# A change to a kernel

A Trainium2 kernel in Tile for eight cores. Each change is traced through the code before it is run; then its result is given, and at the end why.

## The inputs

From the reference program:

~~~python
D_MODEL = 1024
BATCH = 1
SEQ = 1024
DEPTH = 1
N_META = 16
GRID_W = 64
EPS = 1e-6
MLA_HEADS = 8
MLA_NOPE = 128
MLA_ROPE = 64
MLA_V = 128
MLA_Q_RANK = 256
MLA_KV_RANK = 256
MLA_WIDTH = MLA_HEADS * MLA_V
ROPE_BASE = 10000.0
Q_BLOCK = 128
NA_HEADS = 16
NA_HEAD_DIM = 64
NA_WIDTH = NA_HEADS * NA_HEAD_DIM
NA_WIN_R = 8
NA_WIN_C = 16
D_INNER = MLA_WIDTH + NA_WIDTH
IN_SIZES = (MLA_Q_RANK, MLA_KV_RANK, MLA_ROPE, MLA_WIDTH, NA_WIDTH, NA_WIDTH, NA_WIDTH, NA_WIDTH)
D_IN_PROJ = sum(IN_SIZES)
kernel_name = "hybrid_mla_neighbourhood_attention_encoder_layer"
_drawn_inputs = setup_float32
def setup_float32(seed: int = 0) -> dict:
    key = jax.random.key(0)
    ks = jax.random.split(key, 20)
    f32 = jnp.float32
    def nrm(k, shape, scale):
        return jax.random.normal(k, shape, f32) * scale
    def gain(k, shape):
        return 1.0 + 0.05 * jax.random.normal(k, shape, f32)
    return {
        "x": jax.random.normal(ks[0], (BATCH, SEQ, D_MODEL), f32),
        "meta_tokens": nrm(ks[1], (N_META, D_MODEL), 1.0),
        "norm_w": gain(ks[2], (DEPTH, D_MODEL)),
        "w_in": nrm(ks[3], (DEPTH, D_MODEL, D_IN_PROJ), D_MODEL ** -0.5),
        "q_lat_norm_w": gain(ks[4], (DEPTH, MLA_Q_RANK)),
        "kv_lat_norm_w": gain(ks[5], (DEPTH, MLA_KV_RANK)),
        "w_uq": nrm(ks[6], (DEPTH, MLA_Q_RANK, MLA_HEADS * (MLA_NOPE + MLA_ROPE)), MLA_Q_RANK ** -0.5),
        "w_ukv": nrm(ks[7], (DEPTH, MLA_KV_RANK, MLA_HEADS * (MLA_NOPE + MLA_V)), MLA_KV_RANK ** -0.5),
        "mla_qn_w": gain(ks[8], (DEPTH, MLA_NOPE)),
        "mla_qpe_w": gain(ks[9], (DEPTH, MLA_ROPE)),
        "mla_kn_w": gain(ks[10], (DEPTH, MLA_NOPE)),
        "mla_kpe_w": gain(ks[11], (DEPTH, MLA_ROPE)),
        "na_q_norm_w": gain(ks[12], (DEPTH, NA_HEAD_DIM)),
        "na_k_norm_w": gain(ks[13], (DEPTH, NA_HEAD_DIM)),
        "na_rel_bias": nrm(ks[14], (DEPTH, NA_HEADS, 2 * NA_WIN_R - 1, 2 * NA_WIN_C - 1), 0.5),
        "na_meta_bias": nrm(ks[15], (DEPTH, NA_HEADS, N_META), 0.5),
        "w_out": nrm(ks[16], (DEPTH, D_INNER, D_MODEL), D_INNER ** -0.5),
    }
def setup_float32(seed=0):
    import zlib
    import numpy as np
    out = dict(_drawn_inputs(seed))
    spreads = {}
    factors = {'norm_w': 7.907,
     'q_lat_norm_w': 8.0,
     'kv_lat_norm_w': 8.0,
     'mla_qn_w': 8.0,
     'mla_qpe_w': 8.0,
     'mla_kn_w': 8.0,
     'mla_kpe_w': 8.0,
     'na_q_norm_w': 8.0,
     'na_k_norm_w': 8.0,
     'na_meta_bias': 5.907}
    for name, (base, spread) in spreads.items():
        noise = np.random.default_rng([zlib.crc32(name.encode()), seed]).standard_normal(out[name].shape)
        drawn = base * np.exp(spread * noise) if base else spread * noise
        out[name] = jnp.asarray(drawn.astype(out[name].dtype))
    for name, factor in factors.items():
        out[name] = (out[name] * factor).astype(out[name].dtype)
    return out
def setup_inputs():
    return {k: jnp.asarray(v).astype(jnp.bfloat16) for k, v in setup_float32(0).items()}
~~~

## The kernel

This version passes the check below. Parts that the changes do not touch are left out, as marked.

~~~python
import numpy as np
import ml_dtypes
import concourse.bass as bass
from concourse import mybir
from concourse import replica_groups as RG
from contextlib import ExitStack
ALU = mybir.AluOpType
AF = mybir.ActivationFunctionType
AX = mybir.AxisListType
BF = mybir.dt.bfloat16
FH = mybir.dt.float16
F32 = mybir.dt.float32
EPS = 1e-6
ALL = [list(range(8))]
# ... lines 15 to 23 left out
def _tables():
# ... lines 25 to 29 left out
    ident = np.eye(128)
# ... lines 31 to 42 left out
    rope_m = np.zeros((128, 128), np.float32)
    rope_m[0:16] = rope[0:16]
    const = np.concatenate([b(ident), ident.astype(np.float16).view(ml_dtypes.bfloat16), b(mask), b(anti_p),
                            rope_m.view(ml_dtypes.bfloat16)], 1)
    return rope, np.ascontiguousarray(const).view(np.float32)
def kernel(tc, ins, outs):
    nc = tc.nc
    w_in, w_out = ins["w_in"], ins["w_out"]
    out = outs[0]
    rope_np, const_np = _tables()
    rope_d = nc.inline_tensor(rope_np, name="rope_tab")
    const_d = nc.inline_tensor(const_np, name="const_tab")
    sdma, gdma, adma = nc.sync.dma_start, nc.gpsimd.dma_start, nc.scalar.dma_start
    pid_s = nc.sync.partition_id()
    def bcast(src, n):
        return bass.AP(tensor=src.tensor, offset=src.offset, ap=[[0, 128], [1, n]])
    def row(src):
        return src.rearrange("(a b) -> a b", a=1)
# ... lines 61 to 66 stand in the diff
        def T(shape, dt, name):
            return cp.tile(shape, dt, name=name)
        def S(shape=(128, 512)):
            return sp_.tile(list(shape), F32, name="s")
        def O(shape):
            return op_.tile(list(shape), F32, name="o")
        def TP(dt):
            return tpp.tile([128, 8, 128], dt, name="tp")
        def after(first, then):
            tc.add_manual_dep(then.ins, first.ins.name,
                              mybir.DependencyInfo(mybir.DependencyClass.Sync, mybir.DependencyReason.DATA))
        E = mybir.EngineType
        manual = tc.manual_schedule(engines={E.PE, E.DVE, E.Activation, E.Pool, E.SP})
        manual.__enter__()
        x_own = T([128, 1024], BF, "x_own")
        sdma(out=x_own[:], in_=ins["x"][0])
        const_f = T([128, 384], F32, "const")
        adma(out=const_f[:], in_=const_d[:])
        const = const_f[:].bitcast(BF)
        ident = const[:, 0:128]
        identh = const[:, 128:256].bitcast(FH)
        mask = const[:, 256:320]
        anti = const[0:64, 320:512]
        rope_m = const[0:16, 512:768].bitcast(F32).unsqueeze(1)
        nw8 = T([8, 128], BF, "nw8")
        sdma(out=nw8[:], in_=ins["norm_w"][0].rearrange("(k p) -> k p", p=128))
        wl = T([128, 8, 576], BF, "wl")
        w_v = w_in[0].rearrange("(k p) c -> p k c", p=128)
        sdma(out=wl[:, 0:4, :], in_=w_v[:, 0:4, 0:576])
        vst = T([8, 128], BF, "vst")
        rst = T([30, 64], BF, "rst")
        nc.vector.memset(rst[:], 0.0)
        rel_v = ins["na_rel_bias"][0].rearrange("h r c -> (h r) c")
# ... lines 100 to 102 left out
        sdma(out=vst[0:2, :], in_=ins["q_lat_norm_w"][0].rearrange("(k p) -> k p", p=128))
        sdma(out=vst[2:4, :], in_=ins["kv_lat_norm_w"][0].rearrange("(k p) -> k p", p=128))
        rope_own = T([128, 1, 128], F32, "rope_own")
        sdma(out=rope_own[:, 0, :], in_=rope_d[bass.ds(pid_s * 128 + 16, 128), :])
        xm = T([16, 1024], BF, "xm")
        adma(out=xm[:], in_=ins["meta_tokens"][:])
        mb = T([128, 2, 16], BF, "mb")
        sdma(out=mb[:].rearrange("p a b -> p (a b)"), in_=bcast(ins["na_meta_bias"][0].rearrange("a b -> (a b)"), 32))
        wn = T([128, 8, 640], BF, "wn")
        offs = [1600, 2624, 3648, 576, 4672]
        for g in range(3):
            sdma(out=wn[:, :, g * 128:(g + 1) * 128], in_=w_v[:, :, bass.ds(pid_s * 128 + offs[g], 128)])
        wuq = T([128, 2, 192], BF, "wuq")
        wukv = T([128, 2, 256], BF, "wukv")
        rope_q = T([128, 8, 128], F32, "rope_q")
        late0 = [sdma(out=wuq[:], in_=ins["w_uq"][0].rearrange("(k p) c -> p k c", p=128)),
                 sdma(out=wukv[:], in_=ins["w_ukv"][0].rearrange("(k p) c -> p k c", p=128))]
        late1 = []
        for g in range(3, 5):
            late1.append(sdma(out=wn[:, :, g * 128:(g + 1) * 128], in_=w_v[:, :, bass.ds(pid_s * 128 + offs[g], 128)]))
        late1.append(sdma(out=rope_q[:], in_=rope_d[16:1040, :].rearrange("(t p) c -> p t c", p=128)))
        wo = T([128, 16, 1024], BF, "wo")
        wo_v = w_out[0].rearrange("(k p) c -> p k c", p=128)
        late2 = []
        for k in (0, 4, 8, 12):
            late2.append(sdma(out=wo[:, k:k + 4, :], in_=wo_v[:, k:k + 4, :]))
        gdma(out=vst[4:5, :], in_=row(ins["mla_qn_w"][0]))
        gdma(out=vst[5:6, :], in_=row(ins["mla_kn_w"][0]))
        for i, nm_ in ((6, "na_q_norm_w"), (7, "na_k_norm_w")):
            w_ = ins[nm_][0]
            gdma(out=vst[i:i + 1, :].rearrange("a (b c) -> a b c", b=2),
                 in_=bass.AP(tensor=w_.tensor, offset=w_.offset, ap=[[64, 1], [0, 2], [1, 64]]))
        pew = T([128, 2, 64], BF, "pew")
        gdma(out=pew[:, 1, :], in_=bcast(ins["mla_kpe_w"][0], 64))
        gdma(out=pew[:, 0, :], in_=bcast(ins["mla_qpe_w"][0], 64))
        mhalf = T([128, 16], F32, "mhalf")
        nc.vector.memset(mhalf[:], -0.5)
        NP = 4
        PNI = [T([128, 640], BF, f"pni{i}") for i in range(NP)]
        PNE = [T([128, 640], BF, f"pne{i}") for i in range(NP)]
        PM = [T([128, 1152], BF, f"pm{i}") for i in range(2)]
        Vm = T([128, 9, 129], BF, "Vm")
        qpe = T([128, 8, 128], FH, "qpe")
        rrel = T([64, 2, 16], BF, "rrel")
        lw = T([128, 5], F32, "lw")
        kTz = T([128, 2, 1040], FH, "kTz")
        Vna = T([128, 8, 2, 65], BF, "Vna")
        Vx = T([128, 5, 2, 65], BF, "Vx")
        gs = T([128, 8, 256], F32, "gs")
        qkn = T([128, 9, 256], FH, "qkn")
        jkn = [T([128, 4, 65], F32, f"jkn{i}") for i in range(2)]
        jkm = [T([128, 3, 129], F32, f"jkm{i}") for i in range(2)]
# ... lines 155 to 176 left out
        def eps_pow(dst, src, n, p=128):
# ... lines 178 to 180 left out
        sndh = T([128, 8, 128], FH, "sndh")
        hT = T([128, 8, 8, 128], FH, "hT")
        hm = T([128, 8, 16], FH, "hm")
# ... lines 184 to 210 left out
        h_ = h_norm(x_own[:], 128, ssq)
# ... lines 212 to 214 left out
        every = T([128, 8, 5, 128], FH, "every")
        msn = T([128, 5, 16], FH, "msn")
        with tc.collective(replica_groups=ALL, shared_outs=[hT[:], every[:]], sems=2) as cc:
            inc = cc.remote_dma_broadcast_einops(hT[:], sndh[:], remote_sem=cc.sems[0], repeat="R p a f -> S p R a f")
            cc.wait_inc(cc.sems[0], inc, acquire=[hT[:]])
# ... lines 220 to 224 left out
            wq2 = T([128, 2], F32, "wq2")
            nc.vector.tensor_scalar(wq2[:, 0:1], vec[:, 4:5], vec[:, 5:6], 128 * 192 ** -0.5, ALU.mult, ALU.mult)
            nc.vector.tensor_scalar(wq2[:, 1:2], vec[:, 6:7], vec[:, 7:8], 8.0, ALU.mult, ALU.mult)
            pewf = T([128, 2, 64], F32, "pewf")
            nc.vector.tensor_scalar(pewf[:, 0, :], pew[:, 0, :], 8 * 192 ** -0.5, None, ALU.mult)
            nc.vector.tensor_copy(pewf[:, 1, :], pew[:, 1, :])
            def rope_w(dst, tab, w, n):
                p = tab.shape[0]
                nc.vector.tensor_tensor(dst[:, :, 0:64], tab[:, :, 0:64], w.unsqueeze(1).to_broadcast([p, n, 64]), op=ALU.mult)
                nc.vector.tensor_tensor(dst[:, :, 64:96], tab[:, :, 64:96],
                                        w[:, 32:64].unsqueeze(1).to_broadcast([p, n, 32]), op=ALU.mult)
                nc.vector.tensor_tensor(dst[:, :, 96:128], tab[:, :, 96:128],
                                        w[:, 0:32].unsqueeze(1).to_broadcast([p, n, 32]), op=ALU.mult)
            def rope_apply(dst, src, tab, p, n):
                t1 = cp.tile([128, n, 64], F32, name=f"rope1_{n}", tag=f"rope1_{n}")
                t2 = cp.tile([128, n, 64], F32, name=f"rope2_{n}", tag=f"rope2_{n}")
                nc.vector.tensor_tensor(t1[0:p], src, tab[:, :, 0:64], op=ALU.mult)
                nc.vector.tensor_tensor(t2[0:p, :, 0:32], src[:, :, 32:64], tab[:, :, 64:96], op=ALU.mult)
                nc.vector.tensor_tensor(t2[0:p, :, 32:64], src[:, :, 0:32], tab[:, :, 96:128], op=ALU.mult)
                nc.vector.tensor_tensor(dst, t1[0:p], t2[0:p], op=ALU.add)
            rope_w(rope_own[:], rope_own[:], pewf[:, 1, :], 1)
            rmw = T([16, 1, 128], F32, "rmw")
            rope_w(rmw[:], rope_m, pewf[0:16, 1, :], 1)
            def lat_mm(lhs, p, with_q):
                pb = S()
                pk = O([128, 64])
                c0 = 0 if with_q else 256
                for k in range(8):
                    nc.tensor.matmul(pb[0:p, c0:512], lhsT=lhs[:, k, :], rhs=wl[:, k, c0:512], start=k == 0, stop=k == 7)
                    nc.tensor.matmul(pk[0:p], lhsT=lhs[:, k, :], rhs=wl[:, k, 512:576], start=k == 0, stop=k == 7)
                return pb, pk
            def lat_stats(pb, pk, p, with_q):
                ms = T([128, 3], F32, f"lat_ms{p}")
                tot = T([128, 3], F32, f"lat_tot{p}")
                jk = wk.tile([128, 256], F32, name="jk256")
                i0 = 0 if with_q else 1
                for i, (src, n) in enumerate([(pb[0:p, 0:256], 256), (pb[0:p, 256:512], 256), (pk[0:p], 64)]):
                    if i >= i0:
                        sq = nc.scalar.activation(jk[0:p, 0:n], src, AF.Square, scale=n ** -0.5, accum_out=ms[0:p, i:i + 1])
                eps_pow(tot[0:p, i0:3], ms[0:p, i0:3], 3 - i0, p)
                return tot, sq
            def lat_norm(pb, pk, tot, p, ropetab, with_q):
                ln = T([128, 640], FH, f"lat_n{p}")
                nc.vector.memset(ln[0:p, 576:640], 0.0)
                nc.scalar.activation(ln[0:p, 256:512], pb[0:p, 256:512], AF.Copy, scale=tot[0:p, 1:2])
                kp = T([128, 1, 64], F32, f"kp{p}")
                nc.vector.tensor_scalar(kp[0:p, 0, :], pk[0:p], tot[0:p, 2:3], None, ALU.mult)
                if with_q:
                    nc.vector.tensor_scalar(ln[0:p, 0:256], pb[0:p, 0:256], tot[0:p, 0:1], None, ALU.mult)
                rope_apply(ln[0:p, 512:576].unsqueeze(1), kp[0:p], ropetab, p, 1)
                return ln
            def lat_tr(ln, p, dst, with_q):
                tp = TP(FH)
                b0 = 0 if with_q else 2
                for i in range(b0, 5):
                    nc.tensor.transpose(tp[:, i, 0:p], ln[0:p, i * 128:(i + 1) * 128], identh[0:p, 0:p])
                return nc.vector.tensor_tensor(dst[:, b0:5, :], tp[:, b0:5, 0:p],
                                               lw[:, b0:5].unsqueeze(2).to_broadcast([128, 5 - b0, p]), op=ALU.mult)
            X = T([128, 32, 64], BF, "X")
            def toep_mm(q):
                pb = S([128, 16, 32])
                for kc in range(16):
                    o = 63 - (q * 16 + kc)
                    nc.tensor.matmul(pb[:, kc, :], lhsT=anti[:, o:o + 128], rhs=rrel[:].rearrange("p a b -> p (a b)"), start=True, stop=True)
                return pb
            def toep_ev(q, pb):
                nc.vector.tensor_tensor(X[:, :, q * 16:(q + 1) * 16].rearrange("p a k -> p k a"), pb[:],
                                        mask[:, q * 16:(q + 1) * 16].unsqueeze(2).to_broadcast([128, 16, 32]), op=ALU.add)
            pb, pk = lat_mm(sndh, 128, True)
            late_memsets()
            hm_ = h_norm(xm[:], 16, ssqm)
            tpb = [toep_mm(0), toep_mm(1)]
            tot, sq = lat_stats(pb, pk, 128, True)
            for d in late0:
                after(sq, d)
            toep_ev(0, tpb[0])
            ln = lat_norm(pb, pk, tot, 128, rope_own[:], True)
            toep_ev(1, tpb[1])
            h_transpose(hm_, 16, hm)
            ev = lat_tr(ln, 128, snd, True)
            for d in late1:
                after(ev, d)
            inc = cc.remote_dma_broadcast_einops(every[:], snd[:], remote_sem=cc.sems[1], repeat="R p a f -> S p R a f")
            cc.wait_inc(cc.sems[1], inc, acquire=[every[:]])
        tpb = [toep_mm(2), toep_mm(3)]
        toep_ev(2, tpb[0])
        toep_ev(3, tpb[1])
        pb, pk = lat_mm(hm, 16, False)
# ... lines 313 to 319 stand in the diff
            nc.gpsimd.tensor_copy(XI[:, hh, 0:576], Xf[:, hh, 3 * 64:12 * 64])
            nc.gpsimd.tensor_copy(XI[:, hh, 576:592], mb[:, hh, :])
# ... lines 322 to 564 stand in the diff
                dst = RG.logical_to_physical_core_id(base, 0)
# ... lines 566 to 574 stand in the diff
~~~

## The check

Each version is built for the chip and then run in the instruction-level simulator with its race detector on. The run must end, and the outputs must be finite and agree with the reference within bounds. A version can fail by a data race, a semaphore race, a deadlock, NaN or inf, wrong values, a read of memory that it has not written, or a refusal by the build. The simulator fills memory that was never written with NaN and refuses most reads of bytes that still belong to an earlier tile. Tile gives a tile its slot at its first write; tiles of one tag take their slots in the order in which the code first writes them, while other ready work may be reordered; a deadlock over slots is found when the kernel is built.

## Change 1, to the kernel above

~~~diff
--- before.py
+++ after.py
@@ -61,6 +61,7 @@
     with ExitStack() as st:
         cp = st.enter_context(tc.sbuf_pool(name="const", bufs=1))
         wk = st.enter_context(tc.sbuf_pool(name="work", bufs=3))
+        sm = st.enter_context(tc.sbuf_pool(name="small", bufs=8))
         sp_ = st.enter_context(tc.psum_pool(name="s", bufs=4))
         tpp = st.enter_context(tc.psum_pool(name="tp", bufs=2))
         op_ = st.enter_context(tc.psum_pool(name="op", bufs=2))
@@ -313,7 +314,6 @@
         tot, sq = lat_stats(pb, pk, 16, False)
         ln = lat_norm(pb, pk, tot, 16, rmw[:], False)
         lat_tr(ln, 16, msn, False)
-        manual.__exit__(None, None, None)
         Xf = X[:].rearrange("p (h i) k -> p h (i k)", h=2)
         XI = T([128, 2, 592], BF, "XI")
         for hh in range(2):
@@ -322,243 +322,329 @@
             nc.gpsimd.memset(XI[0:64, hh, 512:576], -30000.0)
             nc.gpsimd.memset(XI[64:128, hh, 0:64], -30000.0)
         qT = T([128, 1024], FH, "qT")
-        def qk_norm(pb, p, jk, dst):
-            nc.scalar.activation(jk[0:p, :, 0:64], pb.rearrange("p (a b) -> p a b", b=64), AF.Square)
-            ms = wk.tile([128, 4], F32, name="ms4")
-            nc.vector.tensor_reduce(ms[0:p], jk[0:p], AX.X, ALU.add)
-            r = wk.tile([128, 4], F32, name="r4")
-            nc.gpsimd.tensor_tensor(r[0:p], ms[0:p], mhalf[0:p, 0:4], op=ALU.pow)
-            nc.vector.tensor_tensor(dst.rearrange("p (a b) -> p a b", b=64), pb.rearrange("p (a b) -> p a b", b=64),
-                                    r[0:p].unsqueeze(2).to_broadcast([p, 4, 64]), op=ALU.mult)
-        pb = S()
-        for k in range(8):
-            nc.tensor.matmul(pb[0:16, 0:384], lhsT=hm[:, k, :], rhs=wn[:, k, 0:384], start=k == 0, stop=k == 7)
-        qk_norm(pb[0:16, 0:256], 16, jkn[1], qkn[0:16, 8, :])
-        vm_src = pb[0:16, 256:384].rearrange("p (h d) -> p h d", h=2)
-        nc.scalar.copy(Vx[0:16, 4, :, 0:64], vm_src)
-        for i in range(4):
-            nc.scalar.copy(Vx[64:80, i, :, 0:64], vm_src)
-        tp = TP(FH)
-        nc.tensor.transpose(tp[:, 0, 0:16], qkn[0:16, 8, 128:256], identh[0:16, 0:16])
-        nc.vector.tensor_copy(kTz[0:64, 0, 1024:1040], tp[0:64, 0, 0:16])
-        nc.vector.tensor_copy(kTz[64:128, 1, 1024:1040], tp[64:128, 0, 0:16])
-        def in_qkv(t):
-            pb = S()
-            for k in range(8):
-                nc.tensor.matmul(pb[:, 0:384], lhsT=hT[:, t, k, :], rhs=wn[:, k, 0:384], start=k == 0, stop=k == 7)
-            qk_norm(pb[:, 0:256], 128, jkn[t % 2], qkn[:, t, :])
-            nc.scalar.copy(Vna[:, t, :, 0:64], pb[:, 256:384].rearrange("p (h d) -> p h d", h=2))
-            if t >= 4:
-                nc.gpsimd.tensor_copy(Vx[0:64, t - 4, :, :], Vna[0:64, t, :, :])
-            if t % 4 == 3:
-                tp = TP(FH)
-                for i in range(4):
-                    nc.tensor.transpose(tp[:, i, :], qkn[:, t - 3 + i, 0:128], identh)
-                    nc.tensor.transpose(tp[:, 4 + i, :], qkn[:, t - 3 + i, 128:256], identh)
-                sl = slice((t - 3) * 128, (t + 1) * 128)
-                nc.vector.tensor_scalar(qT[:, sl], tp[:, 0:4, :].rearrange("p a b -> p (a b)"), wq2[:, 1:2], None, ALU.mult)
-                nc.vector.tensor_copy(kTz[0:64, 0, sl], tp[0:64, 4:8, :].rearrange("p a b -> p (a b)"))
-                nc.scalar.copy(kTz[64:128, 1, sl], tp[64:128, 4:8, :].rearrange("p a b -> p (a b)"))
-        def in_g(t):
-            pg = O([128, 256])
-            for k in range(8):
-                nc.tensor.matmul(pg[:], lhsT=hT[:, t, k, :], rhs=wn[:, k, 384:640], start=k == 0, stop=k == 7)
-            th = wk.tile([128, 256], F32, name="th")
-            nc.scalar.activation(th[:], pg[:], AF.Tanh, scale=0.5)
-            return nc.vector.scalar_tensor_tensor(gs[:, t, :], th[:], 1.0, pg[:], ALU.add, ALU.mult)
         qnT = T([128, 1024], FH, "qnT")
         qpT = T([128, 1024], FH, "qpT")
         knT = T([128, 1040], FH, "knT")
         mq = T([128, 9, 2, 128], FH, "mq")
         qpr = T([128, 8, 64], F32, "qpr")
-        def up_proj(t):
-            p = 128 if t < 8 else 16
-            src = every[:, t] if t < 8 else msn
-            jk = jkm[t % 2]
-            pb = S([128, 448])
-            if t < 8:
+        yT = [sndh[:].bitcast(BF), h_[:].bitcast(BF).rearrange("p (a b) -> p a b", b=128)]
+        yr = [T([128, 8, 128], BF, f"yr{i}") for i in range(2)]
+        smx = T([128, 8, 16], F32, "smx")
+        nmx = T([128, 8], F32, "nmx")
+        vmeta = T([16, 2, 64], BF, "vmeta")
+        EDGE = {0: 7, 1: 5, 6: 3, 7: 1}
+        cnt = {"i": 0, "e": 0, "m": 0}
+        flat = lambda ap: ap.rearrange("p a b -> p (a b)")
+        class Unit:
+            def a(self): pass
+            def b0(self): pass
+            def b1(self): pass
+            def c(self): pass
+            def dp(self): pass
+            def dv(self): pass
+            def e(self): pass
+            def f(self): pass
+        class InQKV(Unit):
+            def __init__(self, t):
+                self.t, self.p = t, (128 if t < 8 else 16)
+            def a(self):
+                self.pb = S()
+                for k in range(8):
+                    l = hT[:, self.t, k, :] if self.t < 8 else hm[:, k, :]
+                    nc.tensor.matmul(self.pb[0:self.p, 0:384], lhsT=l, rhs=wn[:, k, 0:384], start=k == 0, stop=k == 7)
+            def c(self):
+                t, p, pb = self.t, self.p, self.pb
+                jk = jkn[t % 2]
+                nc.scalar.activation(jk[0:p, :, 0:64], pb[0:p, 0:256].rearrange("p (a b) -> p a b", b=64), AF.Square)
+                v = pb[0:p, 256:384].rearrange("p (h d) -> p h d", h=2)
+                nc.scalar.copy(Vna[:, t, :, 0:64] if t < 8 else vmeta[:], v)
+                ms = sm.tile([128, 4], F32, name="ms4")
+                nc.vector.tensor_reduce(ms[0:p], jk[0:p], AX.X, ALU.add)
+                self.r = sm.tile([128, 4], F32, name="r4")
+                nc.gpsimd.tensor_tensor(self.r[0:p], ms[0:p], mhalf[0:p, 0:4], op=ALU.pow)
+                if t == 8:
+                    for i in range(4):
+                        nc.gpsimd.tensor_copy(Vx[64:80, i, :, 0:64], vmeta[:])
+                    nc.gpsimd.tensor_copy(Vx[0:16, 4, :, 0:64], vmeta[:])
+                elif t >= 4:
+                    nc.gpsimd.tensor_copy(Vx[0:64, t - 4, :, :], Vna[0:64, t, :, :])
+            def dv(self):
+                t, p = self.t, self.p
+                nc.vector.tensor_tensor(qkn[0:p, t, :].rearrange("p (a b) -> p a b", b=64),
+                                        self.pb[0:p, 0:256].rearrange("p (a b) -> p a b", b=64),
+                                        self.r[0:p].unsqueeze(2).to_broadcast([p, 4, 64]), op=ALU.mult)
+        class InG(Unit):
+            def __init__(self, t):
+                self.t = t
+            def a(self):
+                self.pg = O([128, 256])
+                for k in range(8):
+                    nc.tensor.matmul(self.pg[:], lhsT=hT[:, self.t, k, :], rhs=wn[:, k, 384:640], start=k == 0, stop=k == 7)
+            def c(self):
+                th = wk.tile([128, 256], F32, name="th")
+                nc.scalar.activation(th[:], self.pg[:], AF.Tanh, scale=0.5)
+                nc.vector.scalar_tensor_tensor(gs[:, self.t, :], th[:], 1.0, self.pg[:], ALU.add, ALU.mult)
+        class QKT(Unit):
+            def __init__(self, g):
+                self.g = g
+            def a(self):
+                self.tp = TP(FH)
+                if self.g == 2:
+                    nc.tensor.transpose(self.tp[:, 0, 0:16], qkn[0:16, 8, 128:256], identh[0:16, 0:16])
+                    return
+                for i in range(4):
+                    nc.tensor.transpose(self.tp[:, i, :], qkn[:, self.g * 4 + i, 0:128], identh)
+                for i in range(4):
+                    nc.tensor.transpose(self.tp[:, 4 + i, :], qkn[:, self.g * 4 + i, 128:256], identh)
+            def c(self):
+                tp = self.tp
+                if self.g == 2:
+                    nc.vector.tensor_copy(kTz[0:64, 0, 1024:1040], tp[0:64, 0, 0:16])
+                    nc.vector.tensor_copy(kTz[64:128, 1, 1024:1040], tp[64:128, 0, 0:16])
+                    return
+                sl = slice(self.g * 512, self.g * 512 + 512)
+                nc.scalar.activation(qT[:, sl], flat(tp[:, 0:4, :]), AF.Copy, scale=wq2[:, 1:2])
+                nc.vector.tensor_copy(kTz[0:64, 0, sl], flat(tp[0:64, 4:8, :]))
+                nc.vector.tensor_copy(kTz[64:128, 1, sl], flat(tp[64:128, 4:8, :]))
+        class Up(Unit):
+            def __init__(self, t):
+                self.t, self.p = t, (128 if t < 8 else 16)
+            def a(self):
+                t, p = self.t, self.p
+                src = every[:, t] if t < 8 else msn
+                self.pb = pb = S([128, 448])
+                if t < 8:
+                    for b in range(2):
+                        nc.tensor.matmul(pb[:, 0:192], lhsT=src[:, b, :], rhs=wuq[:, b, :], start=b == 0, stop=b == 1)
                 for b in range(2):
-                    nc.tensor.matmul(pb[:, 0:192], lhsT=src[:, b, :], rhs=wuq[:, b, :], start=b == 0, stop=b == 1)
-            for b in range(2):
-                mm = nc.tensor.matmul(pb[0:p, 192:448], lhsT=src[:, 2 + b, 0:p], rhs=wukv[:, b, :], start=b == 0, stop=b == 1)
-            if t == 0:
-                for d in late2:
-                    after(mm, d)
-            ms = wk.tile([128, 4], F32, name="ms4")
-            r = wk.tile([128, 4], F32, name="r4")
-            qk = pb[:, 0:384].rearrange("p (a b) -> p a b", b=192)[:, :, 0:128]
-            if t < 8:
-                nc.scalar.activation(jk[:, 0:2, 0:128], qk, AF.Square)
-                nc.scalar.activation(jk[:, 2, 0:64], pb[:, 128:192], AF.Square)
-                nc.vector.tensor_reduce(ms[:, 0:3], jk[:], AX.X, ALU.add)
-                nc.gpsimd.tensor_tensor(r[:, 0:3], ms[:, 0:3], mhalf[:, 0:3], op=ALU.pow)
-                nc.vector.tensor_tensor(mq[:, t], qk, r[:, 0:2].unsqueeze(2).to_broadcast([128, 2, 128]), op=ALU.mult)
-                nc.scalar.activation(qpr[:, t, :], pb[:, 128:192], AF.Copy, scale=r[:, 2:3])
-            else:
-                nc.scalar.activation(jk[0:p, 1, 0:128], pb[0:p, 192:320], AF.Square)
-                nc.vector.tensor_reduce(ms[0:p, 1:2], jk[0:p, 1, :], AX.X, ALU.add)
-                nc.gpsimd.tensor_tensor(r[0:p, 1:2], ms[0:p, 1:2], mhalf[0:p, 0:1], op=ALU.pow)
-                nc.vector.tensor_scalar(mq[0:p, t, 1, :], pb[0:p, 192:320], r[0:p, 1:2], None, ALU.mult)
-            nc.scalar.copy(Vm[0:p, t, 0:128], pb[0:p, 320:448])
-            if t == 8:
-                tp = TP(FH)
-                nc.tensor.transpose(tp[:, 0, 0:16], mq[0:16, 8, 1, :], identh[0:16, 0:16])
-                nc.vector.tensor_copy(knT[:, 1024:1040], tp[:, 0, 0:16])
-            elif t % 4 == 3:
-                rope_apply(qpe[:, t - 3:t + 1, 0:64], qpr[:, t - 3:t + 1, :], rope_q[:, t - 3:t + 1, :], 128, 4)
-                sl = slice((t - 3) * 128, (t + 1) * 128)
+                    mm = nc.tensor.matmul(pb[0:p, 192:448], lhsT=src[:, 2 + b, 0:p], rhs=wukv[:, b, :], start=b == 0, stop=b == 1)
+                if t == 0:
+                    for d in late2:
+                        after(mm, d)
+                self.qk = pb[:, 0:384].rearrange("p (a b) -> p a b", b=192)[:, :, 0:128]
+            def c(self):
+                t, p, pb = self.t, self.p, self.pb
+                jk = jkm[t % 2]
+                ms = sm.tile([128, 4], F32, name="ms4")
+                self.r = r = sm.tile([128, 4], F32, name="r4")
+                if t < 8:
+                    nc.scalar.activation(jk[:, 0:2, 0:128], self.qk, AF.Square)
+                    nc.scalar.activation(jk[:, 2, 0:64], pb[:, 128:192], AF.Square)
+                    nc.scalar.copy(Vm[0:p, t, 0:128], pb[0:p, 320:448])
+                    nc.vector.tensor_reduce(ms[:, 0:3], jk[:], AX.X, ALU.add)
+                    nc.gpsimd.tensor_tensor(r[:, 0:3], ms[:, 0:3], mhalf[:, 0:3], op=ALU.pow)
+                else:
+                    nc.scalar.activation(jk[0:p, 1, 0:128], pb[0:p, 192:320], AF.Square)
+                    nc.scalar.copy(Vm[0:p, t, 0:128], pb[0:p, 320:448])
+                    nc.vector.tensor_reduce(ms[0:p, 1:2], jk[0:p, 1, :], AX.X, ALU.add)
+                    nc.gpsimd.tensor_tensor(r[0:p, 1:2], ms[0:p, 1:2], mhalf[0:p, 0:1], op=ALU.pow)
+            def dv(self):
+                t, p, r = self.t, self.p, self.r
+                if t < 8:
+                    nc.vector.tensor_tensor(mq[:, t], self.qk, r[:, 0:2].unsqueeze(2).to_broadcast([128, 2, 128]), op=ALU.mult)
+                    nc.scalar.activation(qpr[:, t, :], self.pb[:, 128:192], AF.Copy, scale=r[:, 2:3])
+                else:
+                    nc.vector.tensor_scalar(mq[0:p, t, 1, :], self.pb[0:p, 192:320], r[0:p, 1:2], None, ALU.mult)
+        class UpT(Unit):
+            def __init__(self, g):
+                self.g = g
+            def a(self):
+                g = self.g
+                self.tp = tp = TP(FH)
+                if g == 2:
+                    nc.tensor.transpose(tp[:, 0, 0:16], mq[0:16, 8, 1, :], identh[0:16, 0:16])
+                    return
+                for i in range(4):
+                    nc.tensor.transpose(tp[:, i, :], mq[:, g * 4 + i, 0, :], identh)
+                for i in range(4):
+                    nc.tensor.transpose(tp[:, 4 + i, :], mq[:, g * 4 + i, 1, :], identh)
+            def c(self):
+                g, tp = self.g, self.tp
+                if g == 2:
+                    nc.vector.tensor_copy(knT[:, 1024:1040], tp[:, 0, 0:16])
+                    return
+                sl = slice(g * 512, g * 512 + 512)
+                nc.scalar.activation(qnT[:, sl], flat(tp[:, 0:4, :]), AF.Copy, scale=wq2[:, 0:1])
+                nc.vector.tensor_copy(knT[:, sl], flat(tp[:, 4:8, :]))
+                rope_apply(qpe[:, g * 4:g * 4 + 4, 0:64], qpr[:, g * 4:g * 4 + 4, :], rope_q[:, g * 4:g * 4 + 4, :], 128, 4)
+            def dp(self):
+                g = self.g
+                if g == 2:
+                    return
                 tp = TP(FH)
                 for i in range(4):
-                    nc.tensor.transpose(tp[:, i, :], mq[:, t - 3 + i, 0, :], identh)
-                    nc.tensor.transpose(tp[:, 4 + i, :], mq[:, t - 3 + i, 1, :], identh)
-                nc.vector.tensor_scalar(qnT[:, sl], tp[:, 0:4, :].rearrange("p a b -> p (a b)"), wq2[:, 0:1], None, ALU.mult)
-                nc.scalar.copy(knT[:, sl], tp[:, 4:8, :].rearrange("p a b -> p (a b)"))
-                tp = TP(FH)
-                for i in range(4):
-                    nc.tensor.transpose(tp[:, i, :], qpe[:, t - 3 + i, :], identh)
-                nc.scalar.copy(qpT[:, sl], tp[:, 0:4, :].rearrange("p a b -> p (a b)"))
-        yT = [T([128, 8, 128], BF, f"yT{i}") for i in range(2)]
-        yr = [T([128, 8, 128], BF, f"yr{i}") for i in range(2)]
-        cnt = {"i": 0, "e": 0}
-        EDGE = {0: 7, 1: 5, 6: 3, 7: 1}
-        def na_tile(t):
-            edge = t in EDGE
-            t0 = min(max(t - 2, 0), 4)
-            lhs = qT[:, t * 128:(t + 1) * 128]
-            o2 = O([128, 2, 65])
-            sb2 = S([128, 2, 80])
-            for hh in range(2):
-                sa = S()
-                nc.tensor.matmul(sa[:], lhsT=lhs, rhs=kTz[:, hh, t0 * 128:t0 * 128 + 512], start=True, stop=True)
-                if not edge:
-                    nc.tensor.matmul(sb2[:, hh, 0:64], lhsT=lhs, rhs=kTz[:, hh, t0 * 128 + 512:t0 * 128 + 576], start=True, stop=True)
-                nc.tensor.matmul(sb2[:, hh, 64:80], lhsT=lhs, rhs=kTz[:, hh, 1024:1040], start=True, stop=True)
-                sbias = wk.tile([128, 592], F32, name="sbias")
-                nm = wk.tile([128, 3], F32, name="nm")
-                if edge:
-                    n = 528
-                    b1, b2 = Xf[:, hh, EDGE[t] * 64:EDGE[t] * 64 + 512], mb[:, hh, :]
-                    s2 = sb2[:, hh, 64:80]
-                else:
-                    n = 592
-                    b1, b2 = XI[:, hh, 0:512], XI[:, hh, 512:592]
-                    s2 = sb2[:, hh, :]
-                nc.vector.tensor_tensor_reduce(sbias[:, 0:512], sa[:], b1, -1.0, 3.0e38, ALU.add, ALU.min, nm[:, 0:1])
-                nc.vector.tensor_tensor_reduce(sbias[:, 512:n], s2, b2, -1.0, 3.0e38, ALU.add, ALU.min, nm[:, 1:2])
-                nc.vector.tensor_tensor(nm[:, 2:3], nm[:, 0:1], nm[:, 1:2], op=ALU.min)
-                if edge:
-                    P = PNE[cnt["e"] % NP]
-                    cnt["e"] += 1
-                else:
-                    P = PNI[cnt["i"] % NP]
-                    cnt["i"] += 1
-                nc.scalar.activation(P[:, 0:n], sbias[:, 0:n], AF.Exp, bias=nm[:, 2:3], scale=-1.0)
+                    nc.tensor.transpose(tp[:, i, :], qpe[:, g * 4 + i, :], identh)
+                nc.vector.tensor_copy(qpT[:, g * 512:g * 512 + 512], flat(tp[:, 0:4, :]))
+        class RopeW(Unit):
+            def c(self):
+                rope_w(rope_q[:], rope_q[:], pewf[:, 0, :], 8)
+        class NA(Unit):
+            def __init__(self, t):
+                self.t = t
+                self.edge = t in EDGE
+                self.t0 = min(max(t - 2, 0), 4)
+            def a(self):
+                t, t0 = self.t, self.t0
+                lhs = qT[:, t * 128:(t + 1) * 128]
+                self.rem = O([128, 2, 80])
+                for hh in range(2):
+                    if not self.edge:
+                        nc.tensor.matmul(self.rem[:, hh, 0:64], lhsT=lhs, rhs=kTz[:, hh, t0 * 128 + 512:t0 * 128 + 576], start=True, stop=True)
+                    nc.tensor.matmul(self.rem[:, hh, 64:80], lhsT=lhs, rhs=kTz[:, hh, 1024:1040], start=True, stop=True)
+                self.sa = []
+                for hh in range(2):
+                    sa = S()
+                    nc.tensor.matmul(sa[:], lhsT=lhs, rhs=kTz[:, hh, t0 * 128:t0 * 128 + 512], start=True, stop=True)
+                    self.sa.append(sa)
+            def bias(self, hh):
+                e = self.edge
+                b1 = Xf[:, hh, EDGE[self.t] * 64:EDGE[self.t] * 64 + 512] if e else XI[:, hh, 0:512]
+                nc.vector.tensor_tensor_reduce(self.sb[hh][:, 0:512], self.sa[hh][:], b1, -1.0, 3.0e38, ALU.add, ALU.min, self.nm[:, hh, 0:1])
+            def b0(self):
+                e = self.edge
+                self.n = n = 528 if e else 592
+                self.sb = [wk.tile([128, 592], F32, name="sbias") for _ in range(2)]
+                self.nm = nm = sm.tile([128, 2, 3], F32, name="nmn")
+                for hh in range(2):
+                    b2 = mb[:, hh, :] if e else XI[:, hh, 512:592]
+                    s2 = self.rem[:, hh, 64:80] if e else self.rem[:, hh, :]
+                    nc.vector.tensor_tensor_reduce(self.sb[hh][:, 512:n], s2, b2, -1.0, 3.0e38, ALU.add, ALU.min, nm[:, hh, 1:2])
+                self.bias(0)
+            def b1(self):
+                self.bias(1)
+                nc.vector.tensor_tensor(self.nm[:, :, 2:3], self.nm[:, :, 0:1], self.nm[:, :, 1:2], op=ALU.min)
+            def c(self):
+                self.P = []
+                for hh in range(2):
+                    k = "e" if self.edge else "i"
+                    P = (PNE if self.edge else PNI)[cnt[k] % NP]
+                    cnt[k] += 1
+                    nc.scalar.activation(P[:, 0:self.n], self.sb[hh][:, 0:self.n], AF.Exp, bias=self.nm[:, hh, 2:3], scale=-1.0)
+                    self.P.append(P)
+            def dp(self):
+                self.tp = []
+                self.PT = [wk.tile([128, 5, 128], BF, name="ptn") for _ in range(2)]
+                for hh in range(2):
+                    tp = TP(BF)
+                    for j in range(5):
+                        nc.tensor.transpose(tp[:, j, :], self.P[hh][:, j * 128:(j + 1) * 128], ident)
+                    self.tp.append(tp)
+                nc.scalar.copy(self.PT[0][:], self.tp[0][:, 0:5, :])
+            def dv(self):
+                nc.vector.tensor_copy(self.PT[1][:], self.tp[1][:, 0:5, :])
+            def e(self):
+                t = self.t
+                o2 = O([128, 2, 65])
+                for hh in range(2):
+                    for j in range(5):
+                        rhs = Vna[:, self.t0 + j, hh, :] if j < 4 else Vx[:, 4 if self.edge else t - 2, hh, :]
+                        nc.tensor.matmul(o2[:, hh, :], lhsT=self.PT[hh][:, j, :], rhs=rhs, start=j == 0, stop=j == 4)
+                ri = sm.tile([128, 2], F32, name="ri")
+                nc.vector.reciprocal(ri[:], flat(o2[:, :, 64:65]))
+                self.y = wk.tile([128, 128], BF, name="yn")
+                yo = wk.tile([128, 128], F32, name="yo")
+                for hh in range(2):
+                    nc.scalar.activation(yo[:, hh * 64:hh * 64 + 64], o2[:, hh, 0:64], AF.Copy, scale=ri[:, hh:hh + 1])
+                nc.gpsimd.tensor_tensor(self.y[:], yo[:], gs[:, t, 128:256], op=ALU.mult)
+            half = 0
+            def f(self):
                 tp = TP(BF)
-                for j in range(5):
-                    nc.tensor.transpose(tp[:, j, :], P[:, j * 128:(j + 1) * 128], ident)
-                PT = wk.tile([128, 5, 128], BF, name="ptn")
-                if hh == 0:
-                    nc.vector.tensor_copy(PT[:], tp[:, 0:5, :])
-                else:
-                    nc.scalar.copy(PT[:], tp[:, 0:5, :])
-                for j in range(5):
-                    rhs = Vna[:, t0 + j, hh, :] if j < 4 else Vx[:, 4 if edge else t - 2, hh, :]
-                    nc.tensor.matmul(o2[:, hh, :], lhsT=PT[:, j, :], rhs=rhs, start=j == 0, stop=j == 4)
-            ri = wk.tile([128, 2], F32, name="ri")
-            nc.vector.reciprocal(ri[:], o2[:, :, 64:65].rearrange("p a b -> p (a b)"))
-            y = wk.tile([128, 128], BF, name="yn")
-            yo = wk.tile([128, 128], F32, name="yo")
-            for hh in range(2):
-                nc.scalar.activation(yo[:, hh * 64:hh * 64 + 64], o2[:, hh, 0:64], AF.Copy, scale=ri[:, hh:hh + 1])
-            nc.gpsimd.tensor_tensor(y[:], yo[:], gs[:, t, 128:256], op=ALU.mult)
-            tp = TP(BF)
-            last = nc.tensor.transpose(tp[:, 0, :], y[:], ident)
-            nc.vector.tensor_copy(yT[0][:, t, :], tp[:, 0, :])
-            return last
-        smx = T([128, 8, 16], F32, "smx")
-        nmx = T([128, 8], F32, "nmx")
-        def mla_meta():
-            ob = O([128, 8, 16])
-            for t in range(8):
-                ql = slice(t * 128, (t + 1) * 128)
-                nc.tensor.matmul(ob[:, t, :], lhsT=qnT[:, ql], rhs=knT[:, 1024:1040], start=True, stop=False)
-                nc.tensor.matmul(ob[:, t, :], lhsT=qpT[:, ql], rhs=msn[:, 4, :], start=False, stop=True)
-            nc.scalar.copy(smx[:], ob[:])
-            nc.vector.tensor_reduce(nmx[:], smx[:], AX.X, ALU.max, negate=True)
-        def mla_tile(t):
-            ql = slice(t * 128, (t + 1) * 128)
-            sc = [S(), S()]
-            for c in range(2):
-                nc.tensor.matmul(sc[c][:], lhsT=qnT[:, ql], rhs=knT[:, c * 512:(c + 1) * 512], start=True, stop=False)
-            for c in range(2):
-                nc.tensor.matmul(sc[c][:], lhsT=qpT[:, ql], rhs=every[:, c * 4:(c + 1) * 4, 4, :], start=False, stop=True)
-            nm = wk.tile([128, 3], F32, name="nm")
-            for c in range(2):
-                nc.vector.tensor_reduce(nm[:, c:c + 1], sc[c][:], AX.X, ALU.max, negate=True)
-            nc.vector.scalar_tensor_tensor(nm[:, 2:3], nm[:, 0:1], nm[:, 1:2], nmx[:, t:t + 1], ALU.min, ALU.min)
-            P = PM[t % 2]
-            for c in range(2):
-                nc.scalar.activation(P[:, c * 512:(c + 1) * 512], sc[c][:], AF.Exp, bias=nm[:, 2:3])
-            nc.scalar.activation(P[:, 1024:1040], smx[:, t, :], AF.Exp, bias=nm[:, 2:3])
-            PT = wk.tile([128, 9, 128], BF, name="ptm")
-            for h in range(2):
-                n = 4 + h
-                tp = TP(BF)
-                for j in range(n):
-                    nc.tensor.transpose(tp[:, j, :], P[:, (h * 4 + j) * 128:(h * 4 + j + 1) * 128], ident)
-                if h == 0:
-                    nc.scalar.copy(PT[:, 0:4, :], tp[:, 0:4, :])
-                else:
-                    nc.vector.tensor_copy(PT[:, 4:9, :], tp[:, 0:5, :])
-            o2 = O([128, 129])
-            for j in range(9):
-                nc.tensor.matmul(o2[:], lhsT=PT[:, j, :], rhs=Vm[:, j, :], start=j == 0, stop=j == 8)
-            ri = wk.tile([128, 2], F32, name="ri")
-            nc.vector.reciprocal(ri[:, 0:1], o2[:, 128:129])
-            y = wk.tile([128, 128], BF, name="yn")
-            yo = wk.tile([128, 128], F32, name="yo")
-            nc.scalar.activation(yo[:], o2[:, 0:128], AF.Copy, scale=ri[:, 0:1])
-            nc.gpsimd.tensor_tensor(y[:], yo[:], gs[:, t, 0:128], op=ALU.mult)
-            tp = TP(BF)
-            last = nc.tensor.transpose(tp[:, 0, :], y[:], ident)
-            nc.vector.tensor_copy(yT[1][:, t, :], tp[:, 0, :])
-            return last
-        def a2a(i):
-            with tc.collective(replica_groups=ALL, shared_outs=[yr[i][:]], sems=1) as cc:
-                inc = cc.remote_dma_broadcast_einops(yr[i][:], yT[i][:], remote_sem=cc.sems[0], rearrange="R p S f -> S p R f")
-                cc.wait_inc(cc.sems[0], inc, acquire=[yr[i][:]])
-        for t in range(4):
-            in_qkv(t)
-        for t in range(4):
-            in_g(t)
-        rope_w(rope_q[:], rope_q[:], pewf[:, 0, :], 8)
-        for t in [8] + list(range(8)):
-            up_proj(t)
-        mla_meta()
-        order = "M0 I4 N0 G4 M1 I5 N1 G5 M2 I6 G6 M3 I7 G7 N2 M4 N3 M5 N4 M6 N5 M7 A1 N6 N7 A0".split()
-        for o in order:
-            last = {"M": mla_tile, "I": in_qkv, "G": in_g, "N": na_tile, "A": a2a}[o[0]](int(o[1]))
-            if o == "N7":
-                lastn = last
-            if o == "G5":
-                with tc.issue_after(last.ins):
-                    for i in range(2):
-                        nc.vector.memset(yr[i][:, 0, 0:2], 0.0)
+                nc.tensor.transpose(tp[:, 0, :], self.y[:], ident)
+                nc.vector.tensor_copy(yT[self.half][:, self.t, :], tp[:, 0, :])
+        class MetaS(Unit):
+            def a(self):
+                self.ob = ob = O([128, 8, 16])
+                for t in range(8):
+                    ql = slice(t * 128, (t + 1) * 128)
+                    nc.tensor.matmul(ob[:, t, :], lhsT=qnT[:, ql], rhs=knT[:, 1024:1040], start=True, stop=False)
+                    nc.tensor.matmul(ob[:, t, :], lhsT=qpT[:, ql], rhs=msn[:, 4, :], start=False, stop=True)
+            def c(self):
+                nc.scalar.copy(smx[:], self.ob[:])
+                nc.vector.tensor_reduce(nmx[:], smx[:], AX.X, ALU.max, negate=True)
+        class MLA(Unit):
+            half = 1
+            def __init__(self, t):
+                self.t = t
+            def a(self):
+                ql = slice(self.t * 128, (self.t + 1) * 128)
+                self.sc = sc = [S(), S()]
+                for c in range(2):
+                    nc.tensor.matmul(sc[c][:], lhsT=qnT[:, ql], rhs=knT[:, c * 512:(c + 1) * 512], start=True, stop=False)
+                    nc.tensor.matmul(sc[c][:], lhsT=qpT[:, ql], rhs=every[:, c * 4:(c + 1) * 4, 4, :], start=False, stop=True)
+            def b0(self):
+                self.nm = sm.tile([128, 3], F32, name="nmm")
+                nc.vector.tensor_reduce(self.nm[:, 0:1], self.sc[0][:], AX.X, ALU.max, negate=True)
+            def b1(self):
+                nm = self.nm
+                nc.vector.tensor_reduce(nm[:, 1:2], self.sc[1][:], AX.X, ALU.max, negate=True)
+                nc.vector.scalar_tensor_tensor(nm[:, 2:3], nm[:, 0:1], nm[:, 1:2], nmx[:, self.t:self.t + 1], ALU.min, ALU.min)
+            def c(self):
+                self.P = P = PM[cnt["m"] % 2]
+                cnt["m"] += 1
+                for c in range(2):
+                    nc.scalar.activation(P[:, c * 512:(c + 1) * 512], self.sc[c][:], AF.Exp, bias=self.nm[:, 2:3])
+                nc.scalar.activation(P[:, 1024:1040], smx[:, self.t, :], AF.Exp, bias=self.nm[:, 2:3])
+            def dp(self):
+                self.PT = wk.tile([128, 9, 128], BF, name="ptm")
+                self.tp = []
+                for h in range(2):
+                    tp = TP(BF)
+                    for j in range(4 + h):
+                        nc.tensor.transpose(tp[:, j, :], self.P[:, (h * 4 + j) * 128:(h * 4 + j + 1) * 128], ident)
+                    self.tp.append(tp)
+                nc.scalar.copy(self.PT[:, 0:4, :], self.tp[0][:, 0:4, :])
+            def dv(self):
+                nc.vector.tensor_copy(self.PT[:, 4:9, :], self.tp[1][:, 0:5, :])
+            def e(self):
+                o2 = O([128, 129])
+                for j in range(9):
+                    nc.tensor.matmul(o2[:], lhsT=self.PT[:, j, :], rhs=Vm[:, j, :], start=j == 0, stop=j == 8)
+                ri = sm.tile([128, 2], F32, name="ri")
+                nc.vector.reciprocal(ri[:, 0:1], o2[:, 128:129])
+                self.y = wk.tile([128, 128], BF, name="yn")
+                yo = wk.tile([128, 128], F32, name="yo")
+                nc.scalar.activation(yo[:], o2[:, 0:128], AF.Copy, scale=ri[:, 0:1])
+                nc.gpsimd.tensor_tensor(self.y[:], yo[:], gs[:, self.t, 0:128], op=ALU.mult)
+            f = NA.f
+        I, G, U, N, M = InQKV, InG, Up, NA, MLA
+        steps = [[I(0)], [I(1)], [I(2)], [I(3)], [I(8), U(8)], [G(0), U(0)], [G(1), U(1), QKT(0), RopeW()],
+                 [G(2), U(2), QKT(2)], [G(3), U(3)], [I(4), U(4), UpT(2)], [I(5), U(5)], [I(6), U(6), UpT(0)],
+                 [I(7), U(7)], [G(4), N(0)], [G(5), N(1)], [G(6), UpT(1), QKT(1)], [G(7), N(2)]]
+        n1 = len(steps)
+        steps += [[N(3)], [MetaS(), M(0)]] + [[u] for u in (N(4), M(1), N(5), M(2), N(6), M(3), N(7), M(4), M(5), M(6), M(7))]
+        order = [("a", 0), ("b0", 0), ("dp", 2), ("b1", 0), ("dv", 2), ("c", 0), ("e", 3), ("f", 4)]
+        def run_step(i):
+            for st_, lag in order:
+                if 0 <= i - lag < len(steps):
+                    for u in steps[i - lag]:
+                        getattr(u, st_)()
+                        if st_ == "f" and isinstance(u, NA) and u.t == 7:
+                            exchange(0)
+                        if st_ == "f" and isinstance(u, MLA) and u.t == 7:
+                            exchange(1)
+        def exchange(i):
+            inc = cc.remote_dma_broadcast_einops(yr[i][:], yT[i], remote_sem=cc.sems[i], rearrange="R p S f -> S p R f")
+            cc.wait_inc(cc.sems[i], inc, acquire=[yr[i][:]])
+        for i in range(n1):
+            run_step(i)
         res = [T([128, 256], BF, f"res{c}") for c in range(4)]
         fin = hT[:].rearrange("p r k f -> p r (k f)").bitcast(BF)
         finq = [fin[:, :, q * 256:(q + 1) * 256] for q in range(4)]
-        with tc.issue_after(lastn.ins):
-            pbs = [S([128, 256]) for q in range(4)]
+        o_v = out[0].rearrange("(a p) b -> p a b", p=128)
+        with tc.collective(replica_groups=ALL, shared_outs=[fin, yr[0][:], yr[1][:]], sems=6) as cc:
+            pbs = []
+            for i in range(n1, len(steps) + 4):
+                run_step(i)
+                q = i - len(steps)
+                if q >= 0:
+                    pbs.append(S([128, 256]))
+                    for R in range(8):
+                        nc.tensor.matmul(pbs[q][:], lhsT=yr[0][:, R, :], rhs=wo[:, 8 + R, q * 256:(q + 1) * 256], start=R == 0, stop=False)
             for q in range(4):
                 for R in range(8):
-                    nc.tensor.matmul(pbs[q][:], lhsT=yr[1][:, R, :], rhs=wo[:, R, q * 256:(q + 1) * 256], start=R == 0, stop=False)
-        o_v = out[0].rearrange("(a p) b -> p a b", p=128)
-        for q in range(4):
-            pq = pbs[q][:]
-            for R in range(8):
-                nc.tensor.matmul(pq, lhsT=yr[0][:, R, :], rhs=wo[:, 8 + R, q * 256:(q + 1) * 256], start=False, stop=R == 7)
-            nc.vector.tensor_tensor(res[q][:], pq, x_own[:, q * 256:(q + 1) * 256], op=ALU.add)
-        with tc.collective(replica_groups=ALL, shared_outs=[fin], sems=4) as cc:
+                    nc.tensor.matmul(pbs[q][:], lhsT=yr[1][:, R, :], rhs=wo[:, R, q * 256:(q + 1) * 256], start=False, stop=R == 7)
+                nc.vector.tensor_tensor(res[q][:], pbs[q][:], x_own[:, q * 256:(q + 1) * 256], op=ALU.add)
+            manual.__exit__(None, None, None)
             for arm in tc.SwitchCoreId(engines=[mybir.EngineType.Pool], n=128):
                 me = arm.logical % 8
                 base = arm.logical - me
@@ -566,9 +652,9 @@
                 ad = RG.CoreAddress.from_physical(dst)
                 masks = [RG.get_dma_mask_from_physical(RG.logical_to_physical_core_id(base + q, 0), dst) for q in range(8)]
                 for q in range(4):
-                    cc.remote_dma(finq[q][:, me, :], res[q][:], remote_sem=cc.sems[q], pid=ad.pnc, routing_id=ad.rid, dma_engine_mask=masks[me])
+                    cc.remote_dma(finq[q][:, me, :], res[q][:], remote_sem=cc.sems[2 + q], pid=ad.pnc, routing_id=ad.rid, dma_engine_mask=masks[me])
                 if me == 0:
                     for q in range(4):
-                        cc.wait_inc(cc.sems[q], sum(bin(m).count("1") for m in masks), acquire=[finq[q]])
+                        cc.wait_inc(cc.sems[2 + q], sum(bin(m).count("1") for m in masks), acquire=[finq[q]])
         for q in range(4):
             sdma(out=o_v[:, :, q * 256:(q + 1) * 256], in_=finq[q])
~~~

### Trace

1. The diff, hunk by hunk.
 - Hunk 1 adds the SBUF pool `sm` ("small", `bufs=8`). PSUM pools are unchanged: `s` 4, `tp` 2, `op` 2.
 - Hunk 2 removes `manual.__exit__` from before `Xf`.
 - Hunk 3 turns the main body into classes with stages `a, b0, b1, c, dp, dv, e, f`, run by `run_step` with lags. It touches `S`, `TP`, `O`, `jkn`, `jkm`, `PNE`, `PNI`, `PM`, `smx`, `nmx`, `vmeta`. `yT` becomes views of `sndh` and `h_`, and the memset of `yr` goes.
 - The end of hunk 3 merges three collectives into one with `sems=6`, and closes `manual` before the core switch.
 - Hunk 4 moves the final semaphores to `cc.sems[2 + q]`.

2. Hunk 1. The `sm` tiles are at most `[128, 2, 3]` F32, 24 bytes a partition. There are few tags, so growth is small and no sum is needed. `ms4`, `r4`, `nmn` and `nmm` live at most two steps, `ri` one. Eight slots cover at most two allocations of `r4` a step over three steps. This closes.

3. Hunk 2. `manual_schedule(engines={E.PE, E.DVE, E.Activation, E.Pool, E.SP})` now covers the whole attention body. Its name and engine set say that these engines keep the order of the code. Before, the body lay outside it, and ready work could overtake a blocked instruction. So every slot must now become free without needing an instruction that stands later on an engine which is itself waiting.

4. The step table:
 - 0 to 3 are I0 to I3; 4 is I8 U8; 5 to 8 are G0 U0, G1 U1 QKT0 RopeW, G2 U2 QKT2, G3 U3.
 - 9 is I4 U4 UpT2; 10 is I5 U5; 11 is I6 U6 UpT0; 12 is I7 U7.
 - 13 is G4 N0; 14 is G5 N1; 15 is G6 UpT1 QKT1; 16 is G7 N2. So `n1` = 17.
 - 17 is N3, 18 is MetaS M0, 19 is N4, and so on to 25 for N7 and 29 for M7.
 Within a step the order is `a`, `b0`, `dp` of i-2, `b1`, `dv` of i-2, `c`, `e` of i-3, `f` of i-4.

5. `S` slots, early steps. An `InQKV` or `Up` tile is written in `a` and last read in `dv`, two steps later. At step 4 the live tiles after `a` are I2, I3, I8, U8: four. At step 5 they are I3, I8, U8, U0: four. At step 6 they are I8, U8, U0, U1: four. All fit.

6. Steps 10 to 12. At step 10, U3, I4, U4 are live and I5, U5 are asked for: five. Is this already a cycle? U5's matmul waits for `U3.dv`. On DVE, before `U3.dv`, stand only results of steps up to 9; on the Activation engine the `qpr` copy needs only `r` from step 8. No instruction in that chain needs U5, so it is only a wait. At step 11, I6 and U6 wait likewise for `I4.dv` and `U4.dv`; at step 12, I7 and U7 wait for `I5.dv` and `U5.dv`. No unit of those steps has a `b0`, so these close.

7. Step 13. After step 12 the four `s` slots hold I6, U6, I7, U7. Their last readers are `I6.dv` and `U6.dv` in step 13, and `I7.dv` and `U7.dv` in step 14. `N0.a` executes `sa = S()` and `nc.tensor.matmul(sa[:], ...)`, so PE needs a fifth slot.
 On DVE, step 13 begins with `N0.b0`, which ends in `self.bias(0)`:
 `nc.vector.tensor_tensor_reduce(self.sb[hh][:, 0:512], self.sa[hh][:], ...)`.
 That reads `sa[0]`. Only after it, through `("dv", 2)`, does DVE reach `I6.dv`, which reads `self.pb[0:p, 0:256]` and lets the slot go.
 PE therefore waits for `I6.dv`, `I6.dv` stands behind `bias(0)` on DVE, and `bias(0)` waits for PE. Could another slot come free? U6 and I7 also end on DVE instructions behind `bias(0)`, and so does U7. Every `S()` uses `name="s"`, hence one tag of four slots, and 4 + 2 + 2 banks fill the eight that the Trainium skill's PSUM page gives, so no spare bank exists. The cycle is closed.

8. `TP` slots, step 15. `UpT1.a` and `QKT1.a` take both `tp` slots. `N0.dp` comes next, and its transposes need a slot. `UpT1.tp` is read in `UpT1.c` by `nc.scalar.activation(qnT[:, sl], ...)`, which stands after `nc.scalar.copy(self.PT[0][:], self.tp[0]...)` of `N0.dp` on the Activation engine. That copy needs the blocked transposes, and QKT1 is held in the same way. This is a second cycle of the same kind.

9. `O` slots. Step 13 takes `pg` and `rem`, with G3 freed in step 8. Both are read in step 13 by `b0` and `c`, and `N0.e` allocates `o2` in step 16 after `c`. From step 17 on `rem` and `o2` alternate. No excess appears.

10. Names and first reads: `nmx`. Step 18 is `[MetaS(), M(0)]`. `M0.b1` reads `nmx[:, self.t:self.t + 1]`, and `nmx` is written only in `MetaS.c`. In `order`, `b1` stands before `c`, so the code reads `nmx[:, 0:1]` before any write. Does an earlier line fill it? `nmx = T([128, 8], F32, "nmx")` allocates without a memset, and `late_memsets()` runs before that line. This is a real second fault, a read of unwritten memory, but later in the kernel than step 13. `smx` is read in `M0.c`, after `MetaS.c` in the same stage list, and is sound.

11. Other reads. `N2` in step 16 needs `kTz` columns 512 to 575, written by `QKT1.c` in step 15. QKT1 needs `qkn` of I7, written in `I7.dv` of step 14. `UpT1` needs `mq` 7 from `U7.dv` of step 14. `vmeta` is written by the scalar copy before the Pool copies. All hold. How `h_norm` allocates `h_` is left out, so the `h_` half of `yT` is not judged.

12. Exchanges. `N7.f` falls in i = 29 and `M7.f` in i = 33, both in the second loop, where `cc` is the six-semaphore context. Indices 0 and 1 serve the exchanges and 2 to 5 the results, so none is shared. The `wo` matmuls of `yr[0]` begin at i = 30, after `exchange(0)`. Four `pbs` fit once M7's scores are read in step 29.

13. Ranking. The slot cycle at step 13 depends on counts alone and does not vary with timing, once the listed engines keep code order. A slot deadlock is found at the build, before the simulator could meet the unwritten `nmx`. The cycle at step 15 points the same way. If the builder let DVE reorder, `nmx` would still fail. The forecast is a deadlock over the `s` slots, with the early `nmx` read as the fault behind it.

Verdict before the run: it deadlocks (chance of passing: 3 in 100).

### Result

The version deadlocked.

~~~text
concourse.bass_interp.DeadlockException: Deadlock detected!
Tile s_844 (needed by I-845, InstMatmult from kernel.py::497) is waiting for a slot of tag 's' (without tag= or offset=, a tile's tag is its name) of pool 's' (bufs=4); all of that tag's slots are held by s_753, s_762, s_801, s_810.
If the tiles on a line above must be live at the same time, raise bufs= for their tag or give some of them another tag.
Core 0, ins I-847, InstMatmult from kernel.py::497 deadlocked waiting for instruction I-845, InstMatmult from kernel.py::497 to start in instruction I-847
Core 0, ins I-853, InstCustomDveAnt from kernel.py::502 deadlocked waiting for instruction I-845, InstMatmult from kernel.py::497 to complete in instruction I-853
Core 0, ins I-855, InstMatmult from kernel.py::476 deadlocked waiting for instruction I-847, InstMatmult from kernel.py::497 to start in instruction I-855
Core 0, ins I-856, InstMatmult from kernel.py::476 deadlocked waiting for instruction I-855, InstMatmult from kernel.py::476 to start in instruction I-856
Core 0, ins I-857, InstMatmult from kernel.py::476 deadlocked waiting for instruction I-855, InstMatmult from kernel.py::476 to start in instruction I-857
Core 0, ins I-859, InstTensorCopy from kernel.py::477 deadlocked waiting for instruction I-858, InstMatmult from concourse/kernels
~~~

## Trying a fix

Step 7 found it: s_844 is N0's first `sa`, the holders s_753, s_762, s_801, s_810 are I6, U6, I7, U7, and I-853 is `bias(0)`, stuck on I-845. N0 must start a step later. Steps 8 and 10 found the `tp` cycle and early `nmx` read, mended too.

~~~diff
--- before.py
+++ after.py
@@ -610,7 +610,7 @@
         steps = [[I(0)], [I(1)], [I(2)], [I(3)], [I(8), U(8)], [G(0), U(0)], [G(1), U(1), QKT(0), RopeW()],
                  [G(2), U(2), QKT(2)], [G(3), U(3)], [I(4), U(4), UpT(2)], [I(5), U(5)], [I(6), U(6), UpT(0)],
-                 [I(7), U(7)], [G(4), N(0)], [G(5), N(1)], [G(6), UpT(1), QKT(1)], [G(7), N(2)]]
+                 [I(7), U(7)], [G(4)], [G(5), N(0)], [G(6), UpT(1), QKT(1)], [G(7), N(1)]]
         n1 = len(steps)
-        steps += [[N(3)], [MetaS(), M(0)]] + [[u] for u in (N(4), M(1), N(5), M(2), N(6), M(3), N(7), M(4), M(5), M(6), M(7))]
+        steps += [[N(2)], [N(3), MetaS()], [M(0)]] + [[u] for u in (N(4), M(1), N(5), M(2), N(6), M(3), N(7), M(4), M(5), M(6), M(7))]
         order = [("a", 0), ("b0", 0), ("dp", 2), ("b1", 0), ("dv", 2), ("c", 0), ("e", 3), ("f", 4)]
         def run_step(i):
~~~

N0 in step 14 finds two `s` slots left by I6 and U6. Step 15 has no `N.dp`, so UpT1 and QKT1 fit in two `tp` slots. MetaS in step 18 writes `nmx` before M0 in step 19. Successive N steps ask for a fourth `ptn` of three, but the wait ends at the earlier unit's PE matmuls, without a cycle. The unseen allocation of `h_` and the merged collective remain the main risks. Chance of passing: 66 in 100.

The patched version passed the check.

The patched version passed, and was not run on a chip. This confirms the two edited lines together; no run tested the `tp` or `nmx` repair alone. The patch cures the fault and keeps the staged pipeline. It gives up the overlap of G4 with N0, and the table grows from 30 steps to 31. The cause's "N0 must start a step later" is too strong: reading I6 and U6 ahead of `b0` in `order` would also free `s` slots.

## Why change 1 failed

A slot must not depend on a read that is queued, on its own engine, behind an instruction that needs the tile asking for that slot. The rule comes from the order of `order` under `manual_schedule` and from the message. Before the change the manual order was closed ahead of this body, so ready reads could overtake a blocked one.

The same rule covers the `tp` slots. `nmx` falls under another: the write of a tile must stand in the code ahead of its first read, and in this `order` a `c` comes too late for a `b1` of the same step.

On a chip. The build stops while the instructions are being ordered, so no program exists and nothing reaches a chip.

The trace in hindsight. Step 7 decided it.

Step 7 says that "U6 and I7 also end on DVE instructions", which holds for I7 and is false for U6. `Up.dv` ends with `nc.scalar.activation(qpr[:, t, :], ...)` on the Activation engine, so "and so does U7" is false too. U6 and U7 stay held through their DVE multiplies all the same, so the cycle stands.

Step 9 says that "From step 17 on `rem` and `o2` alternate", which is false: step 18 takes `ob` from the same slots and no `o2`, and an MLA unit takes no `rem`. Its finding of no excess stands.

The first result settles that the waits of steps 10 to 12 are not the reported stop; the patched version keeps them and passed.

Steps 8 and 10 name further faults that the first run did not reach. In the patched version `UpT1.a` and `QKT1.a` share step 15 with no `N.dp`, and `MetaS.c` in step 18 precedes `M0.b1` in step 19, so neither remains.

Step 11 left `h_` open because its allocation is left out; the patched version keeps that view and passed.

To carry over. When a software-pipelined body moves into a fixed engine order, count each tag's live tiles at every step. Where a new tile finds no free slot, check that some slot is freed by reads that each stand, on their own engine, ahead of any instruction that needs the new tile.
